# A change to a kernel

A Trainium2 kernel in raw Bass. Each change is traced through the code before it is run; then its result is given, and at the end why.

## The inputs

From the reference program:

~~~python
D_MODEL = 1024
BATCH = 1
SEQ = 256
DEPTH = 1
MEM_LEN = 256
D_MIX = D_MODEL
SSD_DIM = D_MIX // 2
SSD_HEAD_DIM = 64
SSD_HEADS = SSD_DIM // SSD_HEAD_DIM
SSD_GROUPS = 2
SSD_STATE = 64
CONV_K = 4
CHUNK = 128
SB_DIM = D_MIX - SSD_DIM
SB_HEAD_DIM = 64
SB_HEADS = SB_DIM // SB_HEAD_DIM
Q_BLOCK = 128
XA_HEADS = 4
XA_HEAD_DIM = 128
XA_DIM = XA_HEADS * XA_HEAD_DIM
D_FF = 4 * D_MODEL
EPS = 1e-5
GN = SSD_GROUPS * SSD_STATE
CONV_DIM = SSD_DIM + 2 * GN
IN_DIM = SSD_DIM + CONV_DIM + SSD_HEADS + 3 * SB_DIM
DEPTH_2 = 2
N_MIXERS = 2
N_CONV_LAYERS = (DEPTH_2 + N_MIXERS - 1) // N_MIXERS
N_NSA_LAYERS = DEPTH_2 // N_MIXERS
CONV_WIDTH = 31
N_HEADS = 16
HEAD_DIM = 64
N_KV = 4
GROUP = N_HEADS // N_KV
ROT_DIM = HEAD_DIM // 4
ROPE_THETA = 500000.0
CMP_LEN = 32
CMP_STRIDE = 16
CMP_HIDDEN = 256
SEL_LEN = 64
SEL_TOPK = 16
WINDOW = 512
D_FF_2 = 2816
FFN_CONV_WIDTH = 3
EPS_2 = 1e-6
PROJ_SIZES = (N_HEADS * HEAD_DIM,) + (N_KV * HEAD_DIM,) * 6 + (3 * N_HEADS,)
def setup_inputs(seed=0):
    out = dict(first_inputs(seed))
    for name, value in second_inputs(seed + 1).items():
        if name != "x":
            out[name + "_2"] = value
    return out
def setup_inputs(seed=0):
    import zlib
    import numpy as np
    out = dict(_drawn_inputs(seed))
    spreads = {}
    factors = {'conv_b': 3.416,
     'ssd_norm_g': 4.237,
     'sb_norm_g': 4.076,
     'norm_xa_g': 8.0,
     'norm_mem_g': 8.0,
     'norm_ff_g': 3.09,
     'conv_b_pw1_2': 3.88,
     'conv_ln_b_2': 4.075,
     'nsa_q_norm_2': 8.0,
     'nsa_kc_norm_2': 8.0,
     'nsa_ks_norm_2': 8.0,
     'nsa_kw_norm_2': 8.0,
     'nsa_pe_k_2': 8.0,
     'ffn_b_dw_2': 4.377}
    for name, (base, spread) in spreads.items():
        noise = np.random.default_rng([zlib.crc32(name.encode()), seed]).standard_normal(out[name].shape)
        drawn = base * np.exp(spread * noise) if base else spread * noise
        out[name] = __import__('jax').numpy.asarray(drawn.astype(out[name].dtype))
    for name, factor in factors.items():
        out[name] = (out[name] * factor).astype(out[name].dtype)
    return out
~~~

## The kernel

This version passes the check below. Parts that the changes do not touch are left out, as marked.

~~~python
from contextlib import ExitStack
import numpy as np
import concourse.bass as bass
from concourse import mybir
P = 128
T = 256
TT = T // P
D = 1024
KD = D // P
CH = 1024
RAW = 6
SPL = 4
AHEAD = 3
SSD_TILES, SSD_HEADS, SB_HEADS = 4, 8, 8
XA_HEADS = 4
# ... lines 16 to 22 stand in the diff
F32 = mybir.dt.float32
F32R = mybir.dt.float32r
ALU = mybir.AluOpType
ACT = mybir.ActivationFunctionType
AX = mybir.AxisListType.X
LAYERS = [("xbc", 6), ("q", 4), ("k", 4), ("z", 4), ("v", 4), ("mem_k", 4), ("mem_v", 4), ("w_out", 8),
          ("xq", 4), ("xo", 4), ("ff", 2 * FF_TILES), ("pw1", 16), ("pw2", 8), ("ffn0", 3 * UP_TILES),
          ("nsa_kc", 2), ("nsa_vc", 2), ("nsa_ks", 2), ("nsa_kw", 2), ("nsa_q", 2),
          ("ck_w1", 4), ("cv_w1", 4), ("nsa_q2", 6), ("nsa_v", 4), ("nsa_out", 8), ("ffn1", 3 * UP_TILES)]
START = {}
_n = 0
for _name, _count in LAYERS:
    START[_name] = _n
    _n += _count
# ... lines 37 to 43 stand in the diff
_n = 0
for _name, _count in VECTORS:
    VCOL[_name] = _n
    _n += _count
# ... lines 48 to 54 stand in the diff
    CCOL[_name] = _n
    _n += _count
N_CONST = _n
SMALLS = [("w_dt", 8 * 8), ("w_gate", 8 * 48), ("ck_w2", 2 * P), ("cv_w2", 2 * P)]
SCOL = {}
# ... lines 60 to 64 left out
NORMS = ["mix", "mem", "ssd", "sb", "xa", "ff", "final", "mix2_0", "ln", "ffn2_0", "mix2_1", "ffn2_1"]
# ... lines 66 to 73 left out
PREPS = ["mix", "xa", "ff", "mix2_0", "ffn2_0", "mix2_1", "ffn2_1"]
PREP = {n: i for i, n in enumerate(PREPS)}
GAIN = {"mix": "mix_g", "xa": "xa_g", "ff": "ff_g", "mix2_0": "mix2_g", "mix2_1": "mix2_g",
# ... lines 77 to 79 left out
SUMMED = ["xa", "ff", "ffn2_0", "ffn2_1"]
def program(nc, x_d, mem_d, stream_d, vec_d, const_d, small_d, out_d):
    stack = ExitStack()
    with stack:
# ... lines 84 to 86 left out
        def sem(name):
            if name not in sems:
                sems[name] = stack.enter_context(nc.semaphore(name))
            return sems[name]
# ... lines 91 to 98 left out
        VEC = sb("VEC", [P, N_VEC])
# ... lines 100 to 108 left out
        def group(specs):
            inner = ExitStack()
            got = {n: sb(n, s, dt, inner) for n, s, dt in specs}
            inner.close()
            return got
        A = group([("XP", [P, 6, T + 4], F32), ("CV", [P, 6, T], F32), ("XB", [P, 6, T], F32),
# ... lines 115 to 129 left out
        XC = MEM[:, 4:8, :].rearrange("p k t -> p (k t)").rearrange("p (a n) -> p a n", a=2)
        XCD = CV[:, 4:6, :].rearrange("p k t -> p (k t)")
        CBM, ACL, DS, DSX = (A[n] for n in ("CBM", "ACL", "DS", "DSX"))
        ST = SQ[:, 7]
        SBE = MEM[:, 0:4, :].rearrange("p k t -> p (k t)").rearrange("p (a n) -> p a n", a=2)
# ... lines 135 to 144 stand in the diff
        GU, UH, UL, TA, APD, CA, SA, VA = (C[n] for n in ("GU", "UH", "UL", "TA", "AP_", "CA", "SA", "VA"))
        E = group([("HS", [P, 6, 2, T], F32),
                   ("QN", [P, 8, T], F32), ("QP", [P, 8, T], F32), ("KN", [P, 2, T], F32), ("KR", [P, 4, T], F32),
                   ("KCV", [P, 4, T], F32), ("CBUF", [P, 2, 4, T], F32),
                   ("NV", [P, TT, 512], F32), ("GT", [P, TT, 48], F32), ("RSN", [P, TT], F32),
# ... lines 150 to 156 left out
        big = stack.enter_context(nc.psum_tensor("big", [P, 4, 512], F32))
# ... lines 158 to 164 left out
        dve_chain, act_chain, pool_chain = sem("dve_chain"), sem("act_chain"), sem("pool_chain")
        def vec(name, i=0):
            return VEC[:, VCOL[name] + i:VCOL[name] + i + 1]
        def gain(name, k):
            return vec(GAIN[name], 8 * int(name[-1]) + k if name[-2] == "_" else k)
        def x_count(name, k):
            return 8 * (PREP[name] - 1) + k + 1
        def con(name, a=0, b=None):
            w = dict(CONSTS)[name]
            return CON[:, CCOL[name] + a:CCOL[name] + (w if b is None else b)]
# ... lines 175 to 179 left out
        for name, count in [("xbc", 6), ("q", 4), ("k", 4), ("z", 4), ("v", 2), ("mem_k", 4), ("mem_v", 2),
                            ("w_out", 8), ("xq", 4), ("xo", 8), ("ff", FF_TILES), ("pw1", 16), ("pw2", 8),
# ... lines 182 to 185 left out
        def ff_up(j):
            return START["ff"] + (0 if j == 0 else 2 * j - 1)
        def ff_down(j):
            return START["ff"] + (2 * j + 2 if j < FF_TILES - 1 else 2 * FF_TILES - 1)
        class Chain:
            def __init__(self, eng, sem_):
                self.eng, self.sem, self.base, self.k, self.turn, self.per = eng, sem_, 0, 0, None, 0
            def add(self, ins):
                self.k += 1
                ins.then_inc(self.sem, 1)
                return self.value()
# ... lines 197 to 199 left out
            def link(self, ins):
                self.eng.wait_ge(self.sem, self.add(ins))
# ... lines 202 to 210 left out
        class Splitter:
# ... lines 212 to 217 left out
            def in_loop(self, turn, per_turn, cs):
                self.one(turn, per_turn, cs)
# ... lines 220 to 223 left out
        XSTAT = DSX[:, :].rearrange("p (s a t) -> p s a t", s=3, a=2)
# ... lines 225 to 267 left out
        def pe_nsa(pe, tile, token_part, three, rstd_columns, chunk_ready, acc_ready):
            def head_sums(n):
# ... lines 270 to 273 left out
                pe.matmul(mis[:, 0, 0:w], con("block_ones"), SH[:, n % 2, 0:w], start=True, stop=True,
                          skip_group_check=True).then_inc(sem("hn_ps"), 1)
            def rotate(n):
# ... lines 277 to 280 left out
                pe.matmul(mis[:, 1, 0:T], con("rope"), x, start=True, stop=True,
# ... lines 282 to 309 left out
            def turn_hidden():
                pe.wait_ge(sem("h1t_done"), 2)
                for i in range(4):
                    ins = pe.transpose(big[:, 0, P * i:P * i + 60], H1T[0:60, i // 2, P * (i % 2):P * (i % 2) + P],
                                       con("ident")[0:60, 0:60])
# ... lines 315 to 358 left out
            def scores(i):
# ... lines 360 to 363 left out
                for q, o, n in ((slice(P, T), 0, T), (slice(0, P), T, P)):
                    for e in range(2):
                        h = slice(64 * e, 64 * e + 64)
# ... lines 367 to 372 left out
            def turn(i):
# ... lines 374 to 376 left out
                for e in range(2):
                    for b in range(3):
                        c = (b + 1) % 3
                        ins = pe.transpose(mis[:, e, c * P:c * P + P], PP(i)[:, e, b * P:b * P + P], con("ident"))
                ins.then_inc(sem("at_t"), 1)
            def outputs(i):
                j, br = i // 2, i % 2
                o = acc[:, j % 2, 0:T]
                if br == 0:
                    q = slice(32 * (j % 4), 32 * (j % 4) + 32)
# ... lines 387 to 399 left out
            def turn_compressed():
                pe.wait_ge(acc_free, TILE["nsa_out"])
                pe.wait_ge(sem("pc_done"), 1)
                for s_ in range(2):
                    for tt in range(TT):
                        ins = pe.transpose(acc[:, 1, s_ * T + tt * P:s_ * T + tt * P + P],
                                           PC.rearrange("p (t j) n -> p t (j n)", t=2)[:, tt, s_ * P:s_ * P + P],
                                           con("ident"))
# ... lines 408 to 417 left out
        def act_nsa(act, ch, sp, rstd):
# ... lines 419 to 444 left out
            def z_high(kv):
                act.wait_ge(sem("zf_done"), kv + 1)
                act.activation(ZH[:, kv], ZF[:, kv], ACT.Copy).then_inc(sem("zh_done"), 1)
# ... lines 448 to 478 left out
            for i in range(STEPS + 5):
                if i < STEPS:
# ... lines 481 to 483 left out
                    for e in range(2):
                        for tt, (a, b) in ((1, (0, T)), (0, (T, P + T))):
                            ins = act.activation(PP(i)[:, e, a:b], big[:, 2 * (i % 2) + e, a:b], ACT.Exp,
                                                 bias=RM3[:, i % 3, e, 2 - 2 * tt:3 - 2 * tt],
# ... lines 488 to 491 left out
                if i == 2:
                    act.wait_ge(sem("pct_ps"), 1)
                    act.activation(PCT.rearrange("p s t -> p (s t)"), acc[:, 1, :], ACT.Copy).then_inc(sem("pct_done"), 1)
                if i >= 6 and i % 2 == 0:
                    j = (i - 6) // 2
                    act.wait_ge(sem("at_o"), 2 * j + 2)
                    act.activation(YH[:, j], acc[:, j % 2, 0:T], ACT.Copy).then_inc(yh_ready, 1)
        def dve_nsa(dve, ch, sp, used, scaled, rstd_done):
# ... lines 500 to 502 left out
            dve.tensor_copy(NCR[:, :, :], con("neg_causal").unsqueeze(1).broadcast_to([P, 2, P])).then_inc(
# ... lines 504 to 514 left out
            def rotated(n):
# ... lines 516 to 519 left out
                link(dve.tensor_tensor(T1[:, n % 2], x, con("cos"), ALU.mult))
                dve.wait_ge(sem("rope_ps"), n + 1)
                dve.tensor_tensor(T2[:, n % 2], mis[:, 1, 0:T], con("sin"), ALU.mult).then_inc(sem("hrot_read"), 1)
                if n < 4:
                    dve.wait_ge(sem("hrot_read"), n + 1)
                    dve.tensor_tensor(KR[:, n], T1[:, n % 2], T2[:, n % 2], ALU.add).then_inc(sem("kr_done"), 1)
            def positions(kv):
# ... lines 527 to 533 left out
                dve.wait_ge(dve_chain, last)
# ... lines 535 to 545 left out
            def hidden_turned():
# ... lines 547 to 556 left out
                dve.wait_ge(dve_chain, last)
                dve.sem_inc(sem("hrep_done"), 1)
            def compressed():
# ... lines 560 to 562 left out
                dve.tensor_tensor(VB[:, :, :], big[:, 1, 0:T].rearrange("p (s d) -> p s d", s=2),
                                  con("v_mask").unsqueeze(1).broadcast_to([P, 2, P]), ALU.mult).then_inc(sem("vb_done"), 1)
# ... lines 565 to 649 left out
        def pool_nsa(pool):
# ... lines 651 to 655 left out
            for n in range(4, NORMED):
                pool.wait_ge(sem("hrot_read"), n + 1)
                pool.tensor_tensor(QP[:, n - 4], T1[:, n % 2], T2[:, n % 2], ALU.add).then_inc(sem("hp_done"), 1)
            for i in range(STEPS):
# ... lines 660 to 665 left out
                for c, n, tt in ((0, 2, 1), (2, 1, 0)):
                    pool.tensor_tensor(g[:, :, c:c + n], inverse[:, :, tt:tt + 1].broadcast_to([P, 2, n]),
                                       gate[:, :, tt:tt + 1].broadcast_to([P, 2, n]), ALU.mult).then_inc(sem("at_rg"), 1)
# ... lines 669 to 674 left out
        def _(sp):
            sp.dma_start(VEC[:], vec_d).then_inc(sem("vec_loaded"), 16)
# ... lines 677 to 702 left out
        def _(pe):
# ... lines 704 to 726 left out
            def rstd_columns(out, name):
                pe.wait_ge(rstd_ready, NORM[name] + 1)
                for tt in range(TT):
                    ins = pe.matmul(out[:, tt:tt + 1], RS[:, tt * P:tt * P + P], con("ident", 0, 1), start=True, stop=True,
                                    skip_group_check=True)
                ins.then_inc(sem("rst_ps"), 1)
            def tile(c, t, hi, lo, base=None, slot=None, bank=None, first=False, norm=None):
# ... lines 734 to 736 left out
                if not first:
# ... lines 738 to 746 left out
            def token_part(c0, t0, hi, lo, i, halves=range(2)):
                if i == 0 and 0 in halves:
# ... lines 749 to 751 left out
                if 0 in halves:
                    chunk_ready(c)
                for k in halves:
# ... lines 755 to 762 left out
                if 1 in halves:
# ... lines 764 to 775 left out
            for j in range(6):
                c = START["xbc"] + j
                tile(c, j, XH, XL, base=xl0 if j == 0 else None, first=j < 2, norm="mix" if j == 0 else None)
# ... lines 779 to 797 left out
            for c in range(TT):
                for j in range(4):
                    ins = pe.transpose(big[:, c, j * P:j * P + P], XB[:, j, c * P:c * P + P], con("ident"))
                ins.then_inc(sem("xs_ps"), 1)
            for c in range(TT):
                for g in range(2):
                    h = slice(64 * g, 64 * g + 64)
# ... lines 805 to 807 left out
            pe.transpose(big[:, 3, 256:384], XB[:, 4, 0:P], con("ident")).then_inc(sem("bt_ps"), 1)
# ... lines 809 to 811 left out
            for c in range(TT):
                pe.matmul(mis[:, 1, 32 + 8 * c:40 + 8 * c], con("tri"), AN[:, c, :], start=True, stop=True,
# ... lines 814 to 818 left out
            for c in range(TT):
                for h in range(8):
                    ins = pe.matmul(big[:, 2 * c + h // 4, (h % 4) * P:(h % 4 + 1) * P], ABC[:, c, h, :], con("tri"),
# ... lines 822 to 840 left out
            def within(c, h):
                p = h // 2
                half = slice(64 * (h % 2), 64 * (h % 2) + 64)
# ... lines 844 to 846 left out
            def carried(h):
                p, gs = h // 2, slice(64 * (h // 4), 64 * (h // 4) + 64)
                half = slice(64 * (h % 2), 64 * (h % 2) + 64)
# ... lines 850 to 863 left out
            def later(h):
                pe.wait_ge(sem("sb_sp"), h + 1)
                z, s = big[:, h % 2, :], SBP[:, h % 2, :]
                pe.matmul(z[:, 0:T], con("neg_upto"), s[:, 0:T], start=False, stop=True, skip_group_check=True)
                pe.matmul(z[:, P:T], con("neg_ones"), s[:, T:T + P], start=False, stop=True, skip_group_check=True)
                pe.matmul(z[:, T:T + P], con("neg_upto"), s[:, T:T + P], start=False, stop=True,
                          skip_group_check=True).then_inc(sem("sb_c"), 1)
            def outputs(h):
                half, p = slice(64 * (h % 2), 64 * (h % 2) + 64), h // 2
# ... lines 873 to 879 left out
            for i in range(SB_HEADS + 2):
# ... lines 881 to 884 left out
                if i < SB_HEADS - 2:
                    token_part(START["mem_v"], TILE["mem_v"], YH, YL, i // 2 + 1, halves=[i % 2])
# ... lines 887 to 903 left out
            def xa_turn(h):
# ... lines 905 to 907 left out
                for m in range(2):
                    for tt in range(TT):
                        ins = pe.transpose(big[:, 2, m * T + tt * P:m * T + tt * P + P],
                                           SEG_P(h)[:, tt, m * P:m * P + P], con("ident"))
# ... lines 912 to 942 left out
            def wide(c, slot, us, first, last):
                chunk_ready(c)
                for m in range(KD):
                    o = big[:, m // 2, (m % 2) * T:(m % 2) * T + T]
                    ins = three(o, slot, m * P, UH[:, us], UL[:, us], first and m % 2 == 0, last)
# ... lines 948 to 951 left out
            C0, T0 = START["ff"], TILE["ff"]
            tile(C0, T0, XH, XL, base=(xl_ready, 8 * PREP["ff"]))
            summed_squares("ff")
# ... lines 955 to 971 left out
            sum_squares("final")
            acc_ready(TILE["pw1"])
            idle_passes(TILE["pw1"], 11)
            def gated(j):
# ... lines 976 to 996 stand in the diff
                return pe.matmul(mis[:, 1, 0:T], ONES[:, :], CX[:, j], start=j == 0, stop=j == KD - 1,
# ... lines 998 to 1011 stand in the diff
            acc_ready(TILE["pw2"])
            idle_passes(TILE["pw2"], 18)
            for j in range(KD):
                tile(START["pw2"] + j, TILE["pw2"] + j, YH, YL, base=(yl_ready, Y_BASE["pw2"]) if j == 0 else None)
            def ffn(i):
# ... lines 1017 to 1021 left out
                def step(c, tl, uc, cs, ts, us, first):
                    tile(c, tl, XH, XL, slot=cs % SPL, bank=ts % 2)
                    tile(c + 1, tl + 1, XH, XL, slot=(cs + 1) % SPL, bank=(ts + 1) % 2)
                    pe.wait_ge(u_low, uc)
                    wide(c + 2, (cs + 2) % SPL, us % 2, first, False)
                for t, js in turns_of_up(pe):
                    cs, ts, us = C0 + 3 * js - 1, T0 + 2 * js, base_u + js
                    step(plus(t, 12, cs), plus(t, 8, ts), plus(t, 4, us), cs, ts, js - 1, js == 1)
# ... lines 1030 to 1039 left out
        def _(act):
            ch = Chain(act, act_chain)
            link = ch.link
            def high(turn, per, cs):
                act.wait_ge(raw_loaded[cs % RAW], plus(turn, 16 * per // RAW, 16 * (cs // RAW + 1)))
                if cs >= SPL:
                    act.wait_ge(w_used, plus(turn, per, cs - SPL + 1))
                act.activation(WH[:, cs % SPL], WR[:, cs % RAW], ACT.Copy).then_inc(w_high, 1)
            sp = Splitter(high)
            def prep_one(name, k):
# ... lines 1050 to 1053 left out
                act.activation(XH[:, k], X[:, k], ACT.Copy, scale=gain(name, k)).then_inc(xh_ready, 1)
# ... lines 1055 to 1058 left out
            def rstd(name, out):
                act.wait_ge(nps_ready, NORM[name] + 1)
                e = EPS[:, int(NORM[name] > NORM["final"]):int(NORM[name] > NORM["final"]) + 1]
                link(act.activation(LNV[:, :], mis[:, 0, 0:T], ACT.Ln, bias=e, scale=1.0 / NORM_DIM.get(name, D)))
                act.activation(out[:, :], LNV[:, :], ACT.Exp, scale=-0.5).then_inc(rstd_ready, 1)
            def y_high(stage, k):
                act.wait_ge(gy_ready, GY_BASE[stage] + k + 1)
                act.activation(YH[:, k], GY[:, k], ACT.Copy).then_inc(yh_ready, 1)
# ... lines 1067 to 1073 left out
            link(act.activation(EAL[:, :], VEC[:, VCOL["a_log"]:VCOL["a_log"] + 8], ACT.Exp))
# ... lines 1075 to 1094 left out
            act.activation(DTE[:, :, :], DTE[:, :, :], ACT.Ln, bias=1.0).then_inc(sem("dte_done"), 1)
# ... lines 1096 to 1105 left out
            def sb_soft(h):
# ... lines 1107 to 1110 left out
                act.activation(e, e, ACT.Ln, bias=1.0).then_inc(sem("sb_ln"), 1)
# ... lines 1112 to 1140 left out
            def xa_exp(h):
                act.wait_ge(sem("xa_nm"), h + 1)
                for tt in range(TT):
                    ch.add(act.activation(SEG_P(h)[:, tt, :], big[:, h % 2, tt * T:tt * T + T], ACT.Exp,
                                          bias=XSTAT[:, 0, h % 2, tt:tt + 1], accum_out=XSTAT[:, 1, h % 2, tt:tt + 1]))
                act.wait_ge(act_chain, ch.value())
                act.sem_inc(sem("xa_p"), 1)
            for i in range(XA_HEADS + 3):
# ... lines 1149 to 1152 left out
                if 2 <= i <= XA_HEADS + 1:
                    h = i - 2
                    act.wait_ge(sem("xa_t"), h + 1)
                    act.activation(XPT(h).rearrange("p m t -> p (m t)"), big[:, 2, :],
                                   ACT.Copy).then_inc(sem("xa_pt"), 1)
                if i >= 3:
                    h = i - 3
                    act.wait_ge(sem("xa_o"), h + 1)
                    act.activation(YH[:, h], XO(h), ACT.Copy).then_inc(yh_ready, 1)
            for i in range(4):
                sp.to(START["xo"] + i + 1 + AHEAD)
                prep_one("ff", 2 * i)
                prep_one("ff", 2 * i + 1)
            gu_ready, u_high = sem("gu_ready"), sem("u_high")
            def u_split(turn, per, us):
                act.wait_ge(gu_ready, plus(turn, per, us + 1))
                act.activation(UH[:, us % 2], GU[:, us % 2], ACT.Copy).then_inc(u_high, 1)
            C0 = START["ff"]
            sp.to(C0 + 1 + AHEAD)
            rstd("ff", RS)
# ... lines 1173 to 1185 left out
                sp.to(C0 + 2 * j + 1 + AHEAD)
            sp.to(START["pw1"] + AHEAD)
            for k in range(KD):
                if k % 2 == 0:
                    act.wait_ge(sem("x_res"), k // 2 + 1)
# ... lines 1191 to 1200 stand in the diff
            for j in range(8):
                sp.to(C0 + 2 * j + 1 + AHEAD)
                act.wait_ge(acc_free, TILE["pw1"] + 2 * j + 1)
# ... lines 1204 to 1212 stand in the diff
                act.activation(SQ[:, k], CX[:, k], ACT.Square).then_inc(sq_ready, 1)
            rstd("ln", RS2)
            for k in range(KD):
                act.wait_ge(gy_ready, GY_BASE["pw2"] + k + 1)
                silu = ch.add(act.activation(GY[:, k], GY[:, k], ACT.Silu, bias=vec("ln_b", k), scale=vec("ln_g", k)))
                if k >= 1:
                    act.wait_ge(act_chain, silu - 1)
                    act.activation(YH[:, k - 1], GY[:, k - 1], ACT.Copy).then_inc(yh_ready, 1)
            act.wait_ge(act_chain, silu)
            act.activation(YH[:, KD - 1], GY[:, KD - 1], ACT.Copy).then_inc(yh_ready, 1)
# ... lines 1223 to 1225 left out
            def ffn(i):
# ... lines 1227 to 1237 left out
                for t, js in turns_of_up(act):
                    cs = C0 + 3 * js - 1
                    if isinstance(t, int):
                        sp.to(cs + 2 + AHEAD)
                        silu(0, js)
                        u_split(0, 0, base_u + js)
                        sp.to(cs + 3 + AHEAD)
                    else:
                        sp.in_loop(t, 12, cs + 3)
                        sp.in_loop(t, 12, cs + 4)
                        silu(t, js)
                        u_split(t, 4, base_u + js)
                        sp.in_loop(t, 12, cs + 5)
# ... lines 1251 to 1255 left out
            act_nsa(act, ch, sp, rstd)
# ... lines 1257 to 1261 left out
        def _(dve):
            ch = Chain(dve, dve_chain)
            link = ch.link
            def low(turn, per, cs):
                dve.wait_ge(w_high, plus(turn, per, cs + 1))
                dve.tensor_tensor(WL[:, cs % SPL], WR[:, cs % RAW], WH[:, cs % SPL].bitcast(F32),
# ... lines 1268 to 1281 left out
            def add_square(name, k, before=[0]):
# ... lines 1283 to 1285 left out
                if k > 1:
                    dve.wait_ge(dve_chain, before[0])
                ins = dve.tensor_tensor(SSUM[:, :], SQ[:, 0] if k == 1 else SSUM[:, :], SQ[:, k], ALU.add)
                if k < KD - 1:
                    before[0] = ch.add(ins)
                else:
                    ins.then_inc(sem("ssum_ready"), 1)
            def residual(ts, k, name):
                dve.tensor_tensor(X[:, k], acc[:, ts % 2, 0:T], X[:, k], ALU.add).then_inc(x_ready, 1)
# ... lines 1295 to 1311 left out
            def conv_in(j):
                x = lambda i: XP[:, j, i:i + T]
                w = lambda i: vec("conv_w", 4 * j + i)
                link(dve.tensor_scalar(CV[:, j], x(0), w(0), vec("conv_b", j), ALU.mult, ALU.add))
                for i in range(1, 4):
                    ins = dve.scalar_tensor_tensor(CV[:, j], x(i), w(i), CV[:, j], ALU.mult, ALU.add)
# ... lines 1318 to 1333 left out
            for j in range(4):
                sp.to(START["k"] + j + 1 + AHEAD)
                used(START["k"] + j)
                for e in range(2):
                    h = slice(64 * e, 64 * e + 64)
                    ins = dve.tensor_tensor(KT[h, e, j], acc[h, (TILE["k"] + j) % 2, 0:T], RS[h, :], ALU.mult)
                ins.then_inc(acc_free, 1)
                for k in (2 * j, 2 * j + 1):
                    dve.scalar_tensor_tensor(GY[:, k], MEM[:, k], vec("mem_g", k), RS2[:, :], ALU.mult,
# ... lines 1343 to 1356 left out
            for tt in range(TT):
                ins = dve.scalar_tensor_tensor(DTR[:, tt], mis[:, 1, tt * 8:tt * 8 + 8], RST[:, tt:tt + 1],
                                               VEC[:, VCOL["dt_bias"]:VCOL["dt_bias"] + 8], ALU.mult, ALU.add)
# ... lines 1360 to 1364 left out
            link(dve.scalar_tensor_tensor(DT[:, :, :], DTR[:, :, :], 0.0, DTE[:, :, :], ALU.max, ALU.add))
            link(dve.scalar_tensor_tensor(AN[:, :, :], DT[:, :, :], -1.0,
                                          EAL[:, :].unsqueeze(1).broadcast_to([P, TT, 8]), ALU.mult, ALU.mult))
            dve.sem_inc(sem("an_done"), 1)
            dve.tensor_copy(ABC.rearrange("p c h l -> p (c h) l"),
                            AN.rearrange("p c h -> p (c h)").unsqueeze(2).broadcast_to([P, 16, P])).then_inc(
# ... lines 1371 to 1376 left out
            for c in range(TT):
                dve.wait_ge(sem("xs_ps"), c + 1)
                link(dve.tensor_tensor(XC[:, c].rearrange("p (h d) -> p h d", h=8),
                                       big[:, c, :].rearrange("p (h d) -> p h d", h=8),
                                       DT[:, c, :].unsqueeze(2).broadcast_to([P, 8, 64]), ALU.mult))
# ... lines 1382 to 1384 left out
            dve.tensor_tensor(CBM.rearrange("p (c g) s -> p g c s", c=2),
                              big[:, 2:4, 0:T].rearrange("p g (c s) -> p g c s", c=2),
                              con("tri").unsqueeze(1).unsqueeze(1).broadcast_to([P, 2, 2, P]),
# ... lines 1388 to 1394 left out
            dve.tensor_tensor(XCD[:, :].rearrange("p (h d) -> p h d", h=8), XC[:, 0].rearrange("p (h d) -> p h d", h=8),
                              DS[:, :].unsqueeze(2).broadcast_to([P, 8, 64]), ALU.mult).then_inc(sem("xcd_done"), 1)
# ... lines 1397 to 1403 left out
            for c in range(TT):
                mem_key(2 + c)
                dve.wait_ge(sem("seg_exp"), c + 1)
                dve.tensor_tensor(MM[c].rearrange("p (g e) l -> p g e l", g=2),
                                  SEG[c].rearrange("p (g e) l -> p g e l", g=2),
                                  CBM[:, 2 * c:2 * c + 2, :].unsqueeze(2).broadcast_to([P, 2, 4, P]),
                                  ALU.mult).then_inc(sem("mm_done"), 1)
            for g in range(2):
                gs = slice(64 * g, 64 * g + 64)
                link(dve.tensor_tensor(CE[gs, :, :], XB[gs, 5, P:T].unsqueeze(1).broadcast_to([64, 4, P]),
# ... lines 1414 to 1418 left out
            strict = con("strict").unsqueeze(1).broadcast_to([P, 2, P])
            def softplus(h):
                dve.wait_ge(sem("sb_ln"), h + 1)
                s = SBP[:, h % 2, :]
                link(dve.scalar_tensor_tensor(s[:, 0:384], big[:, h % 2, 0:384], 0.0, SBE[:, h % 2, 0:384],
                                              ALU.max, ALU.add))
# ... lines 1425 to 1428 left out
            for p in range(4):
                link(dve.scalar_tensor_tensor(XP[:, p, 0:T], XB[:, p], vec("d_skip", p),
                                              big[:, 2 + p // 2, (p % 2) * T:(p % 2) * T + T], ALU.mult, ALU.add))
# ... lines 1432 to 1447 left out
            for i in range(SB_HEADS + 1):
# ... lines 1449 to 1461 left out
                if i == 5:
                    rstd_done("ssd")
                    for k in range(4):
                        dve.scalar_tensor_tensor(GY[:, k], YS(k), vec("ssd_g", k), RS2[:, :], ALU.mult,
# ... lines 1466 to 1468 left out
            for k in range(4):
                dve.scalar_tensor_tensor(GY[:, 4 + k], OS[:, k], vec("sb_g", k), RS2[:, :], ALU.mult,
# ... lines 1471 to 1476 left out
            for i in range(XA_HEADS + 3):
                if 2 <= i <= XA_HEADS + 1:
# ... lines 1479 to 1481 left out
                    dve.tensor_tensor(SEG_P(h), SEG_P(h), XSTAT[:, 2, h % 2, :].unsqueeze(2).broadcast_to([P, TT, T]),
# ... lines 1483 to 1500 left out
            for i in range(4):
                dve.wait_ge(sem("xo_half"), i + 1)
                residual(TILE["xo"] + 2 * i, 2 * i, "ff")
                sp.to(START["xo"] + i + 1 + AHEAD)
                used(START["xo"] + i)
                residual(TILE["xo"] + 2 * i + 1, 2 * i + 1, "ff")
                after_residual(2 * i, "ff")
                after_residual(2 * i + 1, "ff")
            gu_ready, u_low = sem("gu_ready"), sem("u_low")
            def hidden(turn, per, js):
                ts = TILE["ff"] + js
# ... lines 1512 to 1516 left out
            C0 = START["ff"]
            sp.to(C0 + 1 + AHEAD)
            rstd_done("ff")
# ... lines 1520 to 1536 left out
            sp.to(START["pw1"] + AHEAD)
            def add_wide(c, layer, ready, count=1, norm=None):
                for b in range(4):
# ... lines 1540 to 1544 left out
                    dve.tensor_tensor(x, big[:, b, :], x, ALU.add).then_inc(ready, count)
# ... lines 1546 to 1552 left out
            rstd_done("final")
            for k in range(KD):
                dve.scalar_tensor_tensor(X[:, k], X[:, k], vec("final_g", k), RS2[:, :], ALU.mult,
                                         ALU.mult).then_inc(x_ready, 1)
                if k > 0:
# ... lines 1558 to 1563 stand in the diff
                used(START["pw1"] + 2 * j)
                scaled(SG[:, j % 2], TILE["pw1"] + 2 * j, wait=False)
                sp.to(START["pw1"] + 2 * j + 1 + AHEAD)
            def value_half(j):
                sp.to(START["pw1"] + 2 * j + 2 + AHEAD)
                used(START["pw1"] + 2 * j + 1)
                scaled(AT[:, j % 2], TILE["pw1"] + 2 * j + 1, wait=False)
# ... lines 1571 to 1618 stand in the diff
                dve.tensor_tensor(CX[:, k], CX[:, k], MU[:, :], ALU.subtract).then_inc(sem("cx_centred"), 1)
            rstd_done("ln")
            for k in range(KD):
                dve.tensor_tensor(GY[:, k], CX[:, k], RS2[:, :], ALU.mult).then_inc(gy_ready, 1)
            for j in range(KD):
                used(START["pw2"] + j)
                t = TILE["pw2"] + j
                dve.scalar_tensor_tensor(X[:, j], acc[:, t % 2, 0:T], vec("b_pw2", j), X[:, j], ALU.add,
                                         ALU.add).then_inc(x_ready, 1)
                after_residual(j, "ffn2_0")
                sp.to(START["pw2"] + j + 1 + AHEAD)
            def ffn(i):
                C0, T0 = START[f"ffn{i}"], TILE[f"ffn{i}"]
                base_u, base_s = FF_TILES + i * UP_TILES, i * UP_TILES
                def step(turn, js, ca):
                    def w(q):
                        col = VCOL["fconv"] + 4 * (i * UP_TILES + js) + q
                        return VEC[:, col:col + 1] if isinstance(turn, int) else VEC[:, bass.ds(turn * 16 + col, 1)]
# ... lines 1637 to 1644 left out
                    ch.link(dve.tensor_scalar(CA[:, s], APD[:, s, 0:T], w(0), w(3), ALU.mult, ALU.add))
                    ch.link(dve.scalar_tensor_tensor(CA[:, s], APD[:, s, 1:1 + T], w(1), CA[:, s], ALU.mult, ALU.add))
                    dve.scalar_tensor_tensor(CA[:, s], APD[:, s, 2:2 + T], w(2), CA[:, s], ALU.mult,
                                             ALU.add).then_inc(sem("fconv_done"), 1)
# ... lines 1649 to 1664 left out
                for t, js in turns_of_up(dve, ch, 8):
# ... lines 1666 to 1675 left out
            dve_nsa(dve, ch, sp, used, scaled, rstd_done)
            for j in range(KD):
                used(START["nsa_out"] + j)
                residual(TILE["nsa_out"] + j, j, "ffn2_1")
                after_residual(j, "ffn2_1")
                sp.to(START["nsa_out"] + j + 1 + AHEAD)
            dve.memset(APD[:, :, 0:2], 0.0)
            ffn(1)
# ... lines 1684 to 1692 stand in the diff
                    pool.tensor_scalar(G[:, k], X[:, k], gain(name, k), None, ALU.mult).then_inc(sem("g_ready"), 1)
            def y_low(stage, k):
                pool.wait_ge(yh_ready, Y_BASE[stage] + k + 1)
                pool.tensor_tensor(YL[:, k], GY[:, k], YH[:, k].bitcast(F32), ALU.subtract).then_inc(yl_ready, 1)
            def u_low_part(turn, per, us):
# ... lines 1698 to 1708 left out
            for j in range(FF_TILES):
                u_low_part(0, 0, j)
                if 18 <= j < 26:
                    diagonals(j - 18)
# ... lines 1713 to 1723 left out
def _features(v, n):
    return np.ascontiguousarray(v).reshape(n, P).T
def _outer(w, tiles):
    k = w.shape[0] // P
    return w.reshape(k, P, tiles, P).transpose(2, 1, 0, 3).reshape(tiles, P, k * P)
def _token(w):
    return w.reshape(4, 2, P, 512).transpose(0, 2, 1, 3).reshape(4, P, CH)
def _rows(w):
    return w.reshape(-1, P, CH)
def _constants():
    i = np.arange(P)
    f = np.float32
    rope = np.zeros((P, P), f)
# ... lines 1737 to 1741 left out
    inv = (500000.0 ** (-np.arange(half, dtype=f) * (2.0 / 16))).astype(f)
    ang = (np.arange(T, dtype=f)[:, None] * inv[None, :]).astype(f)
    cos, sin = np.ones((P, T), f), np.zeros((P, T), f)
    for b in (0, 64):
        for d in range(16):
            cos[b + d], sin[b + d] = np.cos(ang[:, d % 8]), np.sin(ang[:, d % 8])
    end = np.arange(16) * 16 + 31
    t = np.arange(T).reshape(TT, P).T
    ok = (end[None, None, :] <= t[:, :, None]) & (np.arange(16) < N_CMP)[None, None, :]
    parts = {
        "ident": np.eye(P), "neg_ones": -np.ones((P, P)),
        "neg_upto": -(i[:, None] >= i[None, :]).astype(f), "tri": (i[:, None] <= i[None, :]),
        "strict": (i[:, None] < i[None, :]), "block_ones": (i[:, None] // 64 == i[None, :] // 64),
# ... lines 1755 to 1761 stand in the diff
    import concourse.bacc as bacc
    from concourse.bass_utils import run_bass_kernel_spmd
    a = {k: np.asarray(v) for k, v in inputs.items()}
    w_in = a["w_in"][0]
    z, xbc, dt, q, k, v = np.split(w_in, [512, 1280, 1288, 1800, 2312], axis=1)
# ... lines 1767 to 1773 stand in the diff
        up, down = _outer(w1, FF_TILES), _rows(w2)
        steps = [up[0:1]]
        for j in range(1, FF_TILES):
            steps += [up[j:j + 1], down[j - 1:j]]
        return np.concatenate(steps + [down[FF_TILES - 1:]])
    def ffn(w_up, w_down):
        up, down = _outer(w_up, 2 * UP_TILES), _rows(w_down)
# ... lines 1781 to 1783 left out
        return np.concatenate(steps + [down[UP_TILES - 1:]])
    def cmp_w1(w):
        return w.reshape(4, 4, P, 256).transpose(0, 2, 1, 3).reshape(4, P, CH)
    values = np.stack([nsa[4].reshape(D, 4, 64), nsa[6].reshape(D, 4, 64)], axis=2).reshape(D, 512)
    queries = _outer(nsa[0][:, heads], 8)
# ... lines 1789 to 1795 stand in the diff
              _outer(a["nsa_w_out_2"][0][heads], 8), ffn(a["ffn_w_up_2"][1], a["ffn_w_down_2"][1])]
# ... lines 1797 to 1802 stand in the diff
    fconv = np.concatenate([np.concatenate([a["ffn_w_dw_2"][i], a["ffn_b_dw_2"][i][None]]) for i in range(2)])
    fconv = np.concatenate([taps(fconv[4 * i:4 * i + 4], UP_TILES) for i in range(2)], axis=1)
    columns = {
        "mix_g": _features(a["norm_mix_g"][0], 8), "conv_w": taps(a["conv_w"][0], 6), "conv_b": _features(a["conv_b"][0], 6),
        "d_skip": _features(np.repeat(a["d_skip"][0], 64), 4), "ssd_g": _features(a["ssd_norm_g"][0], 4),
        "sb_g": _features(a["sb_norm_g"][0], 4), "xa_g": _features(a["norm_xa_g"][0], 8),
        "mem_g": _features(a["norm_mem_g"][0], 8), "ff_g": _features(a["norm_ff_g"][0], 8),
# ... lines 1810 to 1817 stand in the diff
        "dt_bias": np.tile(a["dt_bias"], (P, 1)), "a_log": np.tile(a["a_log"], (P, 1)),
    }
    vectors = np.concatenate([columns[n] for n, _ in VECTORS], axis=1)
    def by_tile(w):
        k = w.shape[0] // P
        return w.reshape(k, P, -1).transpose(1, 0, 2).reshape(P, -1)
    gate_cols = np.concatenate([nsa[7][:, 3 * h:3 * h + 3] for h in order], axis=1)
    smalls = np.concatenate([by_tile(dt), by_tile(gate_cols), by_tile(np.tile(a["nsa_ck_w2_2"][0], (1, 2))),
                             by_tile(np.tile(a["nsa_cv_w2_2"][0], (1, 2)))], axis=1)
    def feature_major(x):
        return x[0].T.reshape(KD, P, T).transpose(1, 0, 2)
    arrays = {"x_t": feature_major(a["x"]), "mem_t": feature_major(a["mem"]), "weights": stream, "vectors": vectors,
              "constants": _constants(), "small_weights": smalls}
    arrays = {n: np.ascontiguousarray(x) for n, x in arrays.items()}
# ... lines 1832 to 1837 left out
    return np.ascontiguousarray(got.transpose(1, 0, 2).reshape(D, T).T).reshape(1, T, D)
~~~

## The check

Each version is built for the chip and then run in the instruction-level simulator with its race detector on. The run must end, and the outputs must be finite and agree with the reference within bounds. A version can fail by a data race, a semaphore race, a deadlock, NaN or inf, wrong values, a read of memory that it has not written, or a refusal by the build. The simulator fills memory that was never written with NaN and refuses most reads of bytes that still belong to an earlier tile.

## Change 1, to the kernel above

~~~diff
--- before.py
+++ after.py
@@ -16,7 +16,9 @@
 FF_TILES = 4096 // P
 UP_TILES = 2816 // P
 CONV_W = 31
-PE_TAPS = 18
+QUADS = (CONV_W + 3) // 4
+STACKED = T + 4 * (QUADS - 1)
+UPS = 4
 N_CMP = (T - 32) // 16 + 1
 EPS1, EPS2 = 1e-5, 1e-6
 MASKED = -float(2 ** 100)
@@ -37,7 +39,7 @@
 N_CHUNKS = _n
 VECTORS = [("mix_g", 8), ("conv_w", 24), ("conv_b", 6), ("d_skip", 4), ("ssd_g", 4), ("sb_g", 4), ("xa_g", 8),
            ("mem_g", 8), ("ff_g", 8), ("final_g", 8), ("mix2_g", 16), ("ffn2_g", 16), ("b_pw1", 16),
-           ("w_dw", 8 * CONV_W), ("b_dw", 8), ("ln_g", 8), ("ln_b", 8), ("b_pw2", 8),
+           ("w_dw", 8 * 4 * QUADS), ("b_dw", 8), ("ln_g", 8), ("ln_b", 8), ("b_pw2", 8),
            ("q_g", 1), ("kc_g", 1), ("ks_g", 1), ("kw_g", 1), ("fconv", 2 * UP_TILES * 4),
            ("pe_k", 16), ("pe_v", 16), ("dt_bias", 8), ("a_log", 8)]
 VCOL = {}
@@ -48,7 +50,7 @@
 N_VEC = _n
 CONSTS = [("ident", 128), ("neg_ones", 128), ("neg_upto", 128), ("tri", 128), ("strict", 128),
           ("block_ones", 128), ("rope", 128), ("neg_causal", 128), ("cmp_neg", 32), ("cmp_01", 32),
-          ("v_mask", 128), ("ident2", 64), ("cos", T), ("sin", T)]
+          ("v_mask", 128), ("ident4", 32), ("cos", T), ("sin", T)]
 CCOL = {}
 _n = 0
 for _name, _count in CONSTS:
@@ -135,10 +137,10 @@
         SBP = MEM[:, 4:8, :].rearrange("p k t -> p (k t)").rearrange("p (a n) -> p a n", a=2)
         SBW = CV[:, 0:4, :].rearrange("p k t -> p (k t)").rearrange("p (a n) -> p a n", a=2)
         OS = QT
-        B = group([("SG", [P, 2, T], F32), ("AT", [P, 2, T], F32), ("UP", [P, KD, T + CONV_W - 1], F32),
-                   ("CX", [P, KD, T], F32), ("CD", [P, 2, 2, 2, T], F32), ("MU", [P, T], F32),
-                   ("DG", [P, 4, PE_TAPS, 2, 64], F32)])
-        SG, AT, UPAD, CX, CD, MU, DG = (B[n] for n in ("SG", "AT", "UP", "CX", "CD", "MU", "DG"))
+        B = group([("SG", [P, 2, T], F32), ("AT", [P, 2, T], F32), ("UP", [P, UPS, STACKED + 4], F32),
+                   ("CX", [P, KD, T], F32), ("MU", [P, T], F32), ("STK", [P, UPS, 4, STACKED], F32),
+                   ("DG", [P, KD, 4 * QUADS, 32], F32)])
+        SG, AT, UPAD, CX, MU, STK, DG = (B[n] for n in ("SG", "AT", "UP", "CX", "MU", "STK", "DG"))
         C = group([("GU", [P, 2, T], F32), ("UH", [P, 2, T], F32R), ("UL", [P, 2, T], F32R),
                    ("TA", [P, 2, T], F32), ("AP_", [P, 2, T + 2], F32), ("CA", [P, 2, T], F32),
                    ("SA", [P, 2, T], F32), ("VA", [P, 2, T], F32)])
@@ -976,21 +978,16 @@
                 for i in (2 * j, 2 * j + 1):
                     tile(START["pw1"] + i, TILE["pw1"] + i, XH, XL, base=(xl_ready, 8 * PREP["mix2_0"]) if i == 0 else None,
                          norm="mix2_0" if i == 0 else None)
-            def taps(p):
-                pe.wait_ge(sem("up_ready"), 2 * p + 2)
-                pe.wait_ge(sem("diagonals"), 2 * p + 2)
-                if p >= 2:
-                    pe.wait_ge(sem("cx_whole"), 2 * p - 2)
-                halves = [(r, c, slice(64 * r, 64 * r + 64), slice(64 * c, 64 * c + 64)) for r in range(2) for c in range(2)]
-                for i in range(PE_TAPS):
-                    for r, c, rs, cs in halves:
-                        pe.matmul(big[cs, 2 * (p % 2) + r, 0:T], DG[rs, p, i, c, :], UPAD[rs, 2 * p + c, i:i + T],
-                                  start=i == 0, stop=False, skip_group_check=True)
-                pe.wait_ge(sem("part_done"), 4 * p + 4)
-                for a in range(2):
-                    for r, c, rs, cs in halves:
-                        ins = pe.matmul(big[cs, 2 * (p % 2) + r, 0:T], con("ident2")[rs], CD[rs, p % 2, c, a],
-                                        start=False, stop=a == 1, skip_group_check=True)
+            def taps(j):
+                pe.wait_ge(sem("stacked"), 64 * (j + 1))
+                pe.wait_ge(sem("diagonals"), j + 1)
+                if j >= 4:
+                    pe.wait_ge(sem("cx_whole"), j - 3)
+                for m in range(QUADS):
+                    for g in range(4):
+                        ins = pe.matmul(big[32 * g:32 * g + 32, j % 4, 0:T], DG[:, j, g * QUADS + m, :],
+                                        STK[:, j % UPS, g, 4 * m:4 * m + T], start=m == 0, stop=m == QUADS - 1,
+                                        skip_group_check=True)
                 ins.then_inc(sem("taps_ps"), 1)
             def sum_features(j):
                 pe.wait_ge(sem("cx_whole"), j + 1)
@@ -998,14 +995,12 @@
                                  skip_group_check=True)
             gated(0)
             gated(1)
-            for p in range(4):
-                if p < 3:
-                    gated(2 * p + 2)
-                    gated(2 * p + 3)
-                taps(p)
-                if p >= 1:
-                    sum_features(2 * p - 2)
-                    sum_features(2 * p - 1)
+            for j in range(KD):
+                if j + 2 < KD:
+                    gated(j + 2)
+                taps(j)
+                if j >= 2:
+                    sum_features(j - 2)
             sum_features(KD - 2)
             sum_features(KD - 1).then_inc(sem("mean_ps"), 1)
             sum_squares("ln")
@@ -1191,10 +1186,16 @@
                 act.activation(SQ[:, k], X[:, k], ACT.Square).then_inc(sq_ready, 1)
             rstd("final", RS2)
             prep("mix2_0")
-            def conv_out(p):
-                act.wait_ge(sem("taps_ps"), p + 1)
-                for r in range(2):
-                    act.activation(CX[:, 2 * p + r], big[:, 2 * (p % 2) + r, 0:T], ACT.Copy).then_inc(sem("cx_whole"), 1)
+            def conv_out(j):
+                act.wait_ge(sem("taps_ps"), j + 1)
+                act.activation(CX[:, j], big[:, j % 4, 0:T], ACT.Identity, bias=vec("b_dw", j)).then_inc(sem("cx_whole"), 1)
+            def stack_shifts(j):
+                act.wait_ge(sem("up_ready"), j + 1)
+                if j >= UPS:
+                    act.wait_ge(sem("taps_ps"), j - UPS + 1)
+                for r in range(4):
+                    act.dma_start(STK[32 * r:32 * r + 32, j % UPS],
+                                  UPAD[:, j % UPS, r:r + STACKED].rearrange("(g c) t -> c g t", g=4)).then_inc(sem("stacked"), 16)
             C0 = START["pw1"]
             sp.to(C0 + 1 + AHEAD)
             rstd("mix2_0", RS)
@@ -1204,9 +1205,11 @@
                 act.activation(SG[:, j % 2], SG[:, j % 2], ACT.Sigmoid,
                                bias=vec("b_pw1", 2 * j)).then_inc(sem("gate_done"), 1)
                 sp.to(C0 + 2 * j + 2 + AHEAD)
-                if j % 2 == 1 and j >= 3:
-                    conv_out((j - 3) // 2)
-            conv_out(3)
+                stack_shifts(j)
+                if j >= 3:
+                    conv_out(j - 3)
+            for j in range(KD - 3, KD):
+                conv_out(j)
             act.preload_act_table_set("natural_log_exp_and_others")
             for k in range(KD):
                 act.wait_ge(sem("cx_centred"), k + 1)
@@ -1558,6 +1561,7 @@
                     x_low("mix2_0", k - 1)
             x_low("mix2_0", KD - 1)
             dve.memset(UPAD[:, :, 0:CONV_W - 1], 0.0)
+            dve.memset(UPAD[:, :, CONV_W - 1 + T:], 0.0)
             sp.to(START["pw1"] + 1 + AHEAD)
             rstd_done("mix2_0")
             def gate_half(j):
@@ -1571,48 +1575,14 @@
             def gated(j):
                 dve.wait_ge(acc_free, TILE["pw1"] + 2 * j + 2)
                 dve.wait_ge(sem("gate_done"), j + 1)
-                dve.scalar_tensor_tensor(UPAD[:, j, CONV_W - 1:], AT[:, j % 2], vec("b_pw1", 2 * j + 1), SG[:, j % 2],
+                if j >= UPS:
+                    dve.wait_ge(sem("stacked"), 64 * (j - UPS + 1))
+                dve.scalar_tensor_tensor(UPAD[:, j % UPS, CONV_W - 1:CONV_W - 1 + T], AT[:, j % 2], vec("b_pw1", 2 * j + 1), SG[:, j % 2],
                                          ALU.add, ALU.mult).then_inc(sem("up_ready"), 1)
-            own = CONV_W - PE_TAPS
-            tapped = [0, 0]
-            def taps(p, first, stop):
-                for m in range(first, stop):
-                    c, n = m // own, m % own
-                    j, i = 2 * p + c, PE_TAPS + m % own
-                    x, w, o = UPAD[:, j, i:i + T], vec("w_dw", CONV_W * j + i), CD[:, p % 2, c, n % 2]
-                    if n == 0:
-                        dve.wait_ge(sem("up_ready"), j + 1)
-                        if p >= 2:
-                            dve.wait_ge(sem("taps_ps"), p - 1)
-                        tapped[0] = ch.add(dve.tensor_scalar(o, x, w, vec("b_dw", j), ALU.mult, ALU.add))
-                    elif n == 1:
-                        tapped[1] = ch.add(dve.tensor_scalar(o, x, w, None, ALU.mult))
-                    else:
-                        dve.wait_ge(dve_chain, tapped[n % 2])
-                        ins = dve.scalar_tensor_tensor(o, x, w, o, ALU.mult, ALU.add)
-                        if n < own - 2:
-                            tapped[n % 2] = ch.add(ins)
-                        else:
-                            ins.then_inc(sem("part_done"), 1)
-            for p in range(5):
-                if p < 4:
-                    gate_half(2 * p)
-                if p >= 1:
-                    taps(p - 1, 0, 3)
-                if p < 4:
-                    value_half(2 * p)
-                    gated(2 * p)
-                if p >= 1:
-                    taps(p - 1, 3, 6)
-                if p < 4:
-                    gate_half(2 * p + 1)
-                if p >= 1:
-                    taps(p - 1, 6, 9)
-                if p < 4:
-                    value_half(2 * p + 1)
-                    gated(2 * p + 1)
-                if p >= 1:
-                    taps(p - 1, 9, 2 * own)
+            for j in range(8):
+                gate_half(j)
+                value_half(j)
+                gated(j)
             dve.wait_ge(sem("mean_ps"), 1)
             link(dve.tensor_scalar(MU[:, :], mis[:, 1, 0:T], 1.0 / D, None, ALU.mult))
             for k in range(KD):
@@ -1684,9 +1654,9 @@
         @block.gpsimd
         def _(pool):
             def diagonals(j):
-                w = VEC[:, VCOL["w_dw"] + CONV_W * j:VCOL["w_dw"] + CONV_W * j + PE_TAPS]
-                pool.tensor_tensor(DG[:, j // 2, :, j % 2, :], con("ident2").unsqueeze(1).broadcast_to([P, PE_TAPS, 64]),
-                                   w.unsqueeze(2).broadcast_to([P, PE_TAPS, 64]), ALU.mult).then_inc(sem("diagonals"), 1)
+                w = VEC[:, VCOL["w_dw"] + 4 * QUADS * j:VCOL["w_dw"] + 4 * QUADS * (j + 1)]
+                pool.tensor_tensor(DG[:, j], con("ident4").unsqueeze(1).broadcast_to([P, 4 * QUADS, 32]),
+                                   w.unsqueeze(2).broadcast_to([P, 4 * QUADS, 32]), ALU.mult).then_inc(sem("diagonals"), 1)
             def scaled_x(name):
                 pool.wait_ge(xl_ready, 8 * PREP[name] + 8)
                 for k in range(KD):
@@ -1755,7 +1725,7 @@
         "rope": rope, "neg_causal": np.where(i[None, :] <= i[:, None], 0.0, MASKED),
         "cmp_neg": np.where(ok, 0.0, MASKED).reshape(P, 32), "cmp_01": ok.reshape(P, 32),
         "v_mask": ((i[:, None] % 32) // 16 == i[None, :] // 64) & (i[:, None] % 16 < N_CMP),
-        "ident2": np.concatenate([np.eye(64), np.eye(64)]), "cos": cos, "sin": sin,
+        "ident4": np.concatenate([np.eye(32)] * 4), "cos": cos, "sin": sin,
     }
     return np.concatenate([np.asarray(parts[n], f) for n, _ in CONSTS], axis=1)
 def kernel(**inputs):
@@ -1767,7 +1737,6 @@
     nsa = np.split(a["nsa_w_in_2"][0], list(np.cumsum([1024] + [256] * 6)), axis=1)
     order = [h for s in range(2) for i in range(4) for h in (8 * s + i, 8 * s + 4 + i)]
     heads = np.concatenate([np.arange(64 * h, 64 * h + 64) for h in order])
-    conv_out = np.array([P * (2 * p + c) + 64 * r + i for p in range(4) for r in range(2) for c in range(2) for i in range(64)])
     pw1 = a["conv_w_pw1_2"][0]
     gate_then_a = np.concatenate([np.arange(P) + c for j in range(8) for c in (1024 + P * j, P * j)])
     def ff(w1, w2):
@@ -1789,7 +1758,7 @@
     stream = [_outer(xbc, 6), _outer(q, 4), _outer(k, 4), _outer(z, 4), _token(v), _outer(a["w_xk"][0], 4),
               _token(a["w_xv"][0]), _outer(a["w_out"][0], 8), _outer(a["w_xq"][0], 4),
               _outer(a["w_xo"][0], 8).reshape(4, 2, P, 512).transpose(0, 2, 1, 3).reshape(4, P, CH),
-              ff(a["w_ff1"][0], a["w_ff2"][0]), _outer(pw1[:, gate_then_a], 16), _outer(a["conv_w_pw2_2"][0][conv_out], 8),
+              ff(a["w_ff1"][0], a["w_ff2"][0]), _outer(pw1[:, gate_then_a], 16), _outer(a["conv_w_pw2_2"][0], 8),
               ffn(a["ffn_w_up_2"][0], a["ffn_w_down_2"][0]),
               _outer(nsa[1], 2), _outer(nsa[2], 2), _outer(nsa[3], 2), _outer(nsa[5], 2), queries[:2],
               cmp_w1(a["nsa_ck_w1_2"][0]), cmp_w1(a["nsa_cv_w1_2"][0]), queries[2:], _token(values),
@@ -1797,6 +1766,9 @@
     stream = np.concatenate(stream)
     def taps(w, tiles):
         return w.reshape(w.shape[0], tiles, P).transpose(2, 1, 0).reshape(P, -1)
+    def stacked(w):
+        w = np.concatenate([w, np.zeros((4 * QUADS - CONV_W, D), w.dtype)]).reshape(QUADS, 4, 8, 4, 32)
+        return w.transpose(1, 4, 2, 3, 0).reshape(P, -1)
     def pairs(pe):
         return pe.reshape(16, P).T
     twice = lambda g: np.tile(g.reshape(64, 1), (2, 1))
@@ -1810,8 +1782,8 @@
         "final_g": _features(a["final_g"], 8), "mix2_g": _features(a["mix_norm_g_2"].reshape(-1), 16),
         "ffn2_g": _features(a["ffn_norm_g_2"].reshape(-1), 16),
         "b_pw1": _features(a["conv_b_pw1_2"][0][gate_then_a], 16),
-        "w_dw": taps(a["conv_w_dw_2"][0], 8), "b_dw": _features(a["conv_b_dw_2"][0], 8),
-        "ln_g": _features(a["conv_ln_g_2"][0][conv_out], 8), "ln_b": _features(a["conv_ln_b_2"][0][conv_out], 8),
+        "w_dw": stacked(a["conv_w_dw_2"][0]), "b_dw": _features(a["conv_b_dw_2"][0], 8),
+        "ln_g": _features(a["conv_ln_g_2"][0], 8), "ln_b": _features(a["conv_ln_b_2"][0], 8),
         "b_pw2": _features(a["conv_b_pw2_2"][0], 8), "q_g": twice(a["nsa_q_norm_2"][0]), "kc_g": twice(a["nsa_kc_norm_2"][0]),
         "ks_g": twice(a["nsa_ks_norm_2"][0]), "kw_g": twice(a["nsa_kw_norm_2"][0]), "fconv": fconv,
         "pe_k": pairs(a["nsa_pe_k_2"][0]), "pe_v": pairs(a["nsa_pe_v_2"][0]),
~~~

### Trace

1. Hunks in diff order.
- Constants: `PE_TAPS` goes; `QUADS`=8, `STACKED`=284 and `UPS`=4 arrive.
- `VECTORS`: `w_dw` grows from 248 to 256 columns. `CONSTS`: `ident2` (64) becomes `ident4` (32).
- Group B: `UP` becomes [P,4,288], `CD` goes, `STK` [P,4,4,284] arrives, `DG` becomes [P,8,32,32].
- PE `taps(j)`: `big` banks j%4, semaphores `stacked`, `diagonals`, `cx_whole`, `taps_ps`; the loop around it is rewritten.
- ACT: `conv_out(j)` adds the bias, `stack_shifts(j)` issues four DMAs per j, and the loop is rewritten.
- DVE: a tail memset, `gated` into slot j%4, tap arithmetic removed.
- Pool: new `diagonals`.
- Host: `ident4`, `stacked(w)`, `conv_out` permutation removed from pw2, ln_g and ln_b.

2. Sizes. Old B is 512+512+2288+2048+2048+256+9216 = 16880 floats. New B is 512+512+1152+2048+256+4544+8192 = 17216 floats, 1344 bytes more. B is one of several groups that alias, and groups A and E are partly unprinted, so no total can be formed. Growth is small.

3. Does early `DG` land on live bytes of group C? Pool writes it at ff steps 18 to 25, while C is in use. C holds 7·512+516 = 4100 floats. `DG` starts at 512+512+1152+2048+256+4544 = 9024. It clears C. `STK` starts at 4480 and clears it too.

4. Host layout. `stacked(w)` pads 31 rows to 32, reshapes to (m=8, r=4, j=8, g=4, c=32) and transposes to (r,c,j,g,m). Row 32r+c, column 32j+8g+m holds tap 4m+r of channel 128j+32g+c. Pool reads `4 * QUADS * j` onward, 32 columns, and `ident4` row 32r+c is one at c. `DG[:, j, g * QUADS + m, :]` is therefore the wanted [128,32] stationary operand.

5. Intended arithmetic: `STK[32r+c, slot, g, t] = UPAD[32g+c, t+r]`, read at 4m:4m+256. The sum is w[4m+r]·UPAD[t+4m+r]. For m=7 the read ends at 284, which is `STACKED`. Tap 31 has weight zero. The arithmetic is right if the DMA delivers that layout.

6. Initialised bytes. DMA r=3 reads columns 3 to 286. Columns 0:30 are zeroed, 30:286 come from `gated`, and 286:288 come from `dve.memset(UPAD[:, :, CONV_W - 1 + T:], 0.0)`. Both memsets precede the first `up_ready` instruction on DVE's strict FIFO queue. No NaN tail enters.

7. PSUM. For j=0, g=0..3 write quadrants 0, 32, 64 and 96 of bank 0, each with its own `start` at m=0. The Trainium skill's PSUM page gives the zero region as bank × written quadrants, so interleaved g groups do not clear each other. At j=4 the bank is 0 again; `cx_whole` ≥ 1 means `conv_out(0)` has read it. At j=7, `cx_whole` ≥ 4 covers `conv_out(3)`. Closed.

8. ACT operands: `ACT.Identity` reads 256 fp32 from PSUM with a [P,1] bias, writing fp32 SBUF. Legal. The bias now enters here once, since DVE's use of `b_dw` is removed. CX is in natural feature order, matching the unpermuted pw2, ln_g and ln_b.

9. Deadlock? At j=0 ACT does the sigmoid, `sp.to(C0 + 2 + AHEAD)`, then waits `up_ready` ≥ 1. DVE's `value_half(0)` asks for the same split count, which ACT has just served. At j=3 `conv_out(0)` needs `taps(0)`, behind `gated(2)` on PE, whose chunks are already split. At j=4 DVE waits `stacked` ≥ 64, issued in ACT's trip 0, and ACT waits `taps_ps` ≥ 1. At PE's last trip, `sum_features(5)` needs `cx_whole` ≥ 6, supplied by ACT's final loop. `taps(7)` needs `cx_whole` ≥ 4, supplied in ACT's trip 6. No cycle.

10. Removed block: waits on `part_done` go with its increments. `taps_ps` and `cx_whole` keep matching counts, 8 each. `diagonals` counts 8 and is awaited as j+1, one engine in program order.

11. The `stacked` counter. `stack_shifts(j)` issues four DMAs, each `.then_inc(sem("stacked"), 16)`, so totals are 64, 128, ..., 512. PE waits `64 * (j + 1)`. Is trip j+1's DMA held until trip j's has landed? In `stack_shifts`, ACT's only waits are `up_ready` ≥ j+1 and, from j=4, `taps_ps` ≥ j-3. DVE's `gated(1)` waits on `acc_free`, `gate_done` and no `stacked`. PE runs `gated(1)` before `taps(0)`. So j=1's four DMAs can be issued while j=0's four are in flight, and likewise j=2.

12. Consequence at `taps(0)`: `pe.wait_ge(sem("stacked"), 64)`. With trips 0 and 1 in flight, up to 128 increments are outstanding. The value 64 can be met by, say, 60 from trip 0 and 4 from trip 1. The same issuing queue might seem to close this. The skill's DMA page states that completion is not FIFO per issuing engine, and that two DMAs in flight sharing a semaphore can pass a wait before the earlier has landed; it asks for one semaphore per in-flight slot. Nothing printed closes the suspicion. `raw_loaded[cs % RAW]` shows the slot-wise form elsewhere in this kernel.

13. A middle trip: up to j=3 ACT needs no `taps_ps` in `stack_shifts`, so DMAs of trips 1 to 3 may all be open while PE waits 128. DVE's `gated(4)` waits 64 before overwriting slot 0, with trips 1 to 3 able to contribute to that 64. The last wait, 512, equals the full total and is sound; the earlier ones are not.

14. DMA addresses. The source is `.rearrange("(g c) t -> c g t", g=4)`: dim 0 is 32 partitions, dim 1 steps 32 partitions. The skill's DMA page says the DGE takes the partition from dim 0 only; a later partition step builds and runs but mis-addresses. Here a step of g is 32·1152 = 36864 elements, 147456 bytes inside one partition, and g=3 gives 442368, beyond the partition. On the chip `STK` would be wrong. Whether the simulator follows the flat reading or the chip's is not shown, so its form in the check (wrong values, bad read, refusal) stays open.

15. Weighing. The arithmetic, banks, extents and deadlock questions close. Two faults remain. The semaphore sharing rests on printed lines alone: every `stacked` wait but the last can be met by a different trip's increments. The partition-stepping source is wrong on silicon, with an uncertain symptom in the check. The likeliest first report is a semaphore race on `stacked` at `taps(0)`.

Verdict before the run: it fails with a semaphore race (chance of passing: 24 in 100).

### Result

The version was refused by the build.

~~~text
AssertionError: Cannot rearrange SBTensorHandle or PSumTensorHandle across different partitions
  line 1807, in kernel: program(nc, *args)
  line 1034, in program: @block.scalar
  line 1208, in _: stack_shifts(j)
  line 1198, in stack_shifts: UPAD[:, j % UPS, r:r + STACKED].rearrange("(g c) t -> c g t", g=4)).then_inc(sem("stacked"), 16)
~~~

## Trying a fix

Step 14 found it: the build refuses the `rearrange("(g c) t -> c g t", g=4)` of `UPAD` in `stack_shifts`, since g steps 32 partitions. Each g needs its own copy, 16 per trip. Steps 11 to 13's shared `stacked` count also needs one semaphore per slot.

~~~diff
--- before.py
+++ after.py
@@ -980,5 +980,5 @@
                          norm="mix2_0" if i == 0 else None)
             def taps(j):
-                pe.wait_ge(sem("stacked"), 64 * (j + 1))
+                pe.wait_ge(sem(f"stacked{j % UPS}"), 256 * (j // UPS + 1))
                 pe.wait_ge(sem("diagonals"), j + 1)
                 if j >= 4:
@@ -1195,6 +1195,7 @@
                     act.wait_ge(sem("taps_ps"), j - UPS + 1)
                 for r in range(4):
-                    act.dma_start(STK[32 * r:32 * r + 32, j % UPS],
-                                  UPAD[:, j % UPS, r:r + STACKED].rearrange("(g c) t -> c g t", g=4)).then_inc(sem("stacked"), 16)
+                    for g in range(4):
+                        act.dma_start(STK[32 * r:32 * r + 32, j % UPS, g],
+                                      UPAD[32 * g:32 * g + 32, j % UPS, r:r + STACKED]).then_inc(sem(f"stacked{j % UPS}"), 16)
             C0 = START["pw1"]
             sp.to(C0 + 1 + AHEAD)
@@ -1577,5 +1578,5 @@
                 dve.wait_ge(sem("gate_done"), j + 1)
                 if j >= UPS:
-                    dve.wait_ge(sem("stacked"), 64 * (j - UPS + 1))
+                    dve.wait_ge(sem(f"stacked{j % UPS}"), 256 * (j // UPS))
                 dve.scalar_tensor_tensor(UPAD[:, j % UPS, CONV_W - 1:CONV_W - 1 + T], AT[:, j % 2], vec("b_pw1", 2 * j + 1), SG[:, j % 2],
                                          ALU.add, ALU.mult).then_inc(sem("up_ready"), 1)
~~~

Each copy now moves 32 partitions of 284 floats to 32 partitions, with the partition in dim 0 on both sides. Sixteen copies give 256 per trip; trip j+4 adds to the same semaphore only after `taps_ps` and `up_ready`, hence after the PE and DVE waits for trip j. Three more semaphores, up to 48 open copies and unprinted users of the aliased bytes are the remaining risks. They look small beside the closed counts. Chance of passing: 80 in 100.

The patched version passed the check.

The run confirms that the sixteen copies per trip build and that their layout, the counts of 256 and the waits agree with the check; the patched version was not run on a chip. The patch cures the refused pattern and keeps the change's stacking and the overlap of trips. It gives up four copies per trip for sixteen, 128 in all. No run tested the per-slot semaphores alone, so their need is not proven by a run.

## Why change 1 failed

The deciding rule is one about the access pattern: an SBUF operand's partitions may not be split with one part moved to a later dimension. It comes from the builder's assertion during tracing, so no semaphore or timing enters, and the refused version yields no program. The DMA page of the Trainium skill has the same limit underneath: partitions come from dim 0 only. Before the change no copy was needed: PE read `UPAD[rs, 2 * p + c, i:i + T]` directly, with the partition whole in dim 0.

The trace in hindsight. Step 14 reached the right line and arithmetic, then left the symptom open. It named a refusal only as one of three possibilities, leaned on "builds and runs but mis-addresses", and did not ask whether the `rearrange` method itself would accept the pattern. On that point the skill page, which says such patterns build, and the message differ: here the builder's method refuses. The printed code hinted at it: other rearranges of SBUF tensors, such as `MEM[:, 4:8, :].rearrange("p k t -> p (k t)")`, keep p whole and first.

Step 15 then ranked `stacked` first, although a refusal while tracing comes before any simulated wait. The race of steps 11 to 13 was never reached, so no run shows it. It follows from the counts: trip 1's increments are ordered neither after PE's wait for 64 nor after the trip 0 increments which that wait counts. In the patched version a slot's next increments come after the waits on its previous ones.

Step 6 is not contradicted: the patched version leaves both memset lines as they are, and it passed the check.

To carry over. When a change adds a rearranged SBUF operand to a DMA, check that the partition axis stays whole in dim 0; one that splits it and moves a part later can be refused while the kernel is traced, so rank it ahead of any race.
